# A change to a kernel

A Trainium2 kernel in raw Bass. Each change is traced through the code before it is run; then its result is given, and at the end why.

## The inputs

From the reference program:

~~~python
D_MODEL = 1024
BATCH = 1
SEQ = 512
DEPTH = 1
D_MIX = D_MODEL
D_HGRN = D_MIX // 2
HGRN_HEAD_DIM = 128
HGRN_HEADS = D_HGRN // HGRN_HEAD_DIM
HGRN_CHUNK = 64
D_ATTN = D_MIX - D_HGRN
ATTN_HEAD_DIM = 64
ATTN_HEADS = D_ATTN // ATTN_HEAD_DIM
DILATED_PATTERNS = ((128, 1), (512, 4), (2048, 16))
D_IN_PROJ = 4 * D_HGRN + 3 * D_ATTN
N_EXPERTS = 32
TOP_K = 4
D_EXPERT = D_MODEL
SWIGLU_ALPHA = 1.702
SWIGLU_LIMIT = 7.0
MOE_BLOCK = 128
NORM_EPS = 1e-6
kernel_name = 'hymba_hgrn2_dilated_moe_block'
_drawn_inputs = setup_inputs
def setup_inputs(seed: int = 0) -> dict:
    key = jax.random.key(seed)
    ks = jax.random.split(key, 16)
    f32 = jnp.float32
    nrm = lambda k, shape, scale: jax.random.normal(k, shape, f32) * scale
    return {
        'x': jax.random.normal(ks[0], (BATCH, SEQ, D_MODEL), f32),
        'norm1_g': 1.0 + nrm(ks[1], (DEPTH, D_MODEL), 0.02),
        'w_in': nrm(ks[2], (DEPTH, D_MODEL, D_IN_PROJ), D_MODEL ** -0.5),
        'hgrn_lb_logits': nrm(ks[3], (DEPTH + 1, D_HGRN), 0.5),
        'hgrn_norm_g': 1.0 + nrm(ks[4], (DEPTH, D_HGRN), 0.02),
        'attn_norm_g': 1.0 + nrm(ks[5], (DEPTH, D_ATTN), 0.02),
        'w_out': nrm(ks[6], (DEPTH, D_MIX, D_MODEL), D_MIX ** -0.5),
        'norm2_g': 1.0 + nrm(ks[7], (DEPTH, D_MODEL), 0.02),
        'router_w': nrm(ks[8], (DEPTH, D_MODEL, N_EXPERTS), D_MODEL ** -0.5),
        'router_b': nrm(ks[9], (DEPTH, N_EXPERTS), 0.01),
        'w_up': nrm(ks[10], (DEPTH, N_EXPERTS, D_MODEL, 2 * D_EXPERT), D_MODEL ** -0.5),
        'b_up': nrm(ks[11], (DEPTH, N_EXPERTS, 2 * D_EXPERT), 0.01),
        'w_down': nrm(ks[12], (DEPTH, N_EXPERTS, D_EXPERT, D_MODEL), D_EXPERT ** -0.5),
        'b_down': nrm(ks[13], (DEPTH, N_EXPERTS, D_MODEL), 0.01),
        'final_norm_g': 1.0 + nrm(ks[14], (D_MODEL,), 0.02),
    }
def setup_inputs(seed=0):
    import zlib
    import numpy as np
    out = dict(_drawn_inputs(seed))
    spreads = {}
    factors = {'hgrn_norm_g': 3.163, 'b_up': 8.0, 'b_down': 8.0, 'final_norm_g': 2.872}
    for name, (base, spread) in spreads.items():
        noise = np.random.default_rng([zlib.crc32(name.encode()), seed]).standard_normal(out[name].shape)
        drawn = base * np.exp(spread * noise) if base else spread * noise
        out[name] = __import__('jax').numpy.asarray(drawn.astype(out[name].dtype))
    for name, factor in factors.items():
        out[name] = (out[name] * factor).astype(out[name].dtype)
    return out
~~~

## The kernel

This version passes the check below. Parts that the changes do not touch are left out, as marked.

~~~python
import math
from contextlib import ExitStack
import numpy as np
import concourse.bass as bass
from concourse import mybir
F32 = mybir.dt.float32
F32R = mybir.dt.float32r
I32 = mybir.dt.int32
ALU = mybir.AluOpType
ACT = mybir.ActivationFunctionType
AX = mybir.AxisListType
P = 128
SEQ = 512
TT = SEQ // P
D = 1024
DK = D // P
# ... lines 17 to 22 left out
NE = 32
TOPK = 4
# ... lines 25 to 30 left out
MAXX = 16
# ... lines 32 to 34 left out
UPC = DK
DNC = DK // 2
NC = UPC + DNC
def shape_constants():
# ... lines 39 to 43 left out
    cols["before"] = (p < f) * 1.0
    cols["iota"] = np.broadcast_to(f, (P, P)) * 1.0
# ... lines 46 to 54 left out
    cols["chunk_go"] = np.broadcast_to((np.arange(SEQ) % CH != 0)[None, :], (P, SEQ)) * 1.0
    cols["tile_go"] = np.broadcast_to((np.arange(TT * NE) % NE != 0)[None, :], (P, TT * NE)) * 1.0
    cols["tok"] = P * np.arange(TT)[None, :] + p - SEQ
    cols["dump_row"] = np.concatenate([SEQ + p, 0 * p], 1)
    cols["expert_row"] = (p % NE == np.arange(NE + 2)[None, :]) * 1.0
    cols["item"] = np.broadcast_to(np.arange(MAXX)[None, :], (P, MAXX)) * 1.0
    at, where = 0, {}
# ... lines 62 to 65 left out
def hybrid_moe_block(nc, x, norm1_g, w_in, lb_logits, hgrn_g, attn_g, w_out, norm2_g, router_w,
# ... lines 67 to 74 left out
    with ctx:
        sems = {}
        def S(name):
            if name not in sems:
                sems[name] = ctx.enter_context(nc.semaphore(name))
            return sems[name]
        top = [16512]
        def at(name, shape, dt=F32):
            size = int(np.prod(shape[1:])) * 4
            t = nc.alloc_sbuf_tensor_at(name, shape, dt, offset=top[0])
            top[0] += -(-size // 32) * 32
            return t
        CW = max(b for _, b in where.values())
        C = at("shape_consts", [P, CW])
        def cst(name):
            a, b = where[name]
            return C[:, a:b]
        ident, ones = cst("ident"), cst("ones")
# ... lines 93 to 99 stand in the diff
        rb_row = at("rb_row", [1, NE])
        shared = top[0]
        def over(name, shape, offset, dt=F32):
            return nc.alloc_sbuf_tensor_at(name, shape, dt, offset=offset)
        X = at("x_rows", [P, TT, D])
        ht0 = top[0]
        HT = at("h_T", [P, DK, SEQ])
        wb0 = top[0]
        Wb = at("w_buf", [P, 2, DK, 512])
        fk0 = top[0]
# ... lines 110 to 112 left out
        g0 = top[0]
        G = at("gate_T", [P, HH, SEQ])
        v0 = top[0]
# ... lines 116 to 119 left out
        oa0 = top[0]
        OA = at("attn_rows", [P, TT, HALF])
        rw_sb = at("router_w_sb", [P, DK, NE])
        hg0 = top[0]
# ... lines 124 to 138 left out
        HX = over("h_high", [P, DK, SEQ], ht0, F32R)
        HL = over("h_low", [P, DK, SEQ], shared, F32R)
        WPH = over("w_in_high", [P, 4, DK, P], wb0, F32R)
        WPL = over("w_in_low", [P, 4, DK, P], wb0 + 16384, F32R)
        WPR = over("w_in_raw", [P, 2, DK, P], oa0)
        XN = over("x_scaled", [P, TT, D], fk0)
        junk = over("x_sq", [P, D], g0)
        ZR = over("zero_rows", [P, D], hg0)
        E = over("scores", [P, 2, 1280], fk0)
        PTs = over("probs_T", [P, 2, 1280], fk0 + 10240)
        osq = over("attn_sq", [P, TT, DH], fk0 + 20480)
        assert fk0 + 20480 + 1024 <= g0
        H2T = HT[:, 0:HH, :].rearrange("p k s -> p (k s)").rearrange("p (b k m) -> p b k m", b=2, m=P)
        H2 = over("h2_rows", [P, TT, D], v0)
        G2 = over("g2_rows", [P, D], v0 + 16384)
        bias_raw = over("bias_raw", [64, NF + D], v0 + 20480)
        LG = over("router_work", [P, 8, TT * NE], oa0)
        assert v0 + 20480 + 12288 <= oa0 and oa0 + 8192 <= hg0
        top[0] = hg0
        raw = [at(f"w_raw{n}", [P, NF]) for n in range(6)]
        end = max(top[0], hg0 + 46 * 1024 + 512)
        assert end <= nc.sbuf_usable_end, (end, nc.sbuf_usable_end)
        raw += [over(f"w_raw{n}", [P, NF], fk0 + (n - 6) * 8192) for n in range(6, 9)]
        raw += [over(f"w_raw{n}", [P, NF], fk0 + (n - RAW) * 8192) for n in range(9, RAW)]
        assert fk0 + 3 * 8192 <= g0
        wh = over("w_high", [P, SPL, NF], g0, F32R)
        wl = over("w_low", [P, SPL, NF], g0 + SPL * 8192, F32R)
        assert g0 + 2 * SPL * 8192 <= hg0
        top[0] = shared
# ... lines 168 to 173 stand in the diff
        ah = at("a_high", [P, DK, P], F32R)
        al0 = top[0]
        al = at("a_low", [P, DK, P], F32R)
        Y = at("y_rows", [P, D])
        SEL = at("slot_sel", [P, TT, P])
        BSU = at("bias_sel_up", [64, P], F32R)
        BSD = at("bias_sel_down", [64, P], F32R)
        IDXG = at("gather_rows", [P, 1], I32)
# ... lines 182 to 187 stand in the diff
        PS = ctx.enter_context(nc.psum_tensor("psum", [P, 8, 512], F32))
        vec_T = small[:, 0:24]
        g1c, lbc, hgc, agc = small[:, 0:8], small[:, 8:16], small[:, 16:20], small[:, 20:24]
        ss1, r1 = small[:, 24:28], small[:, 28:32]
        lbe = small[:, 32:40]
        lbm, lbz, lb, oml = small[:, 40:44], small[:, 44:48], small[:, 48:52], small[:, 52:56]
        mx, nmx = small[:, 56:64], small[:, 64:72]
        den, rden = small[:, 72:80], small[:, 80:88]
        ss2, r2 = small[:, 88:92], small[:, 92:96]
        ssa, ra = small[:, 96:128], small[:, 128:160]
        dec = small[:, 160:192]
        rtmp = small[:, 192:224]
        top8 = small[:, 224:256].rearrange("p (t n) -> p t n", n=8)
# ... lines 201 to 206 stand in the diff
            jobs += [(g, j) for j in range(4)]
        BETWEEN = ("g", "aq", "ak", "av")
        for h in range(HH):
            g = BETWEEN[h]
# ... lines 211 to 226 left out
        jobs += [("pos",)]
# ... lines 228 to 243 left out
        GROUPS = {"f": 1, "g": 3, "q": 0, "v": 2, "aq": 4, "ak": 5, "av": 6}
        GORDER = ["f", "q", "v", "g", "aq", "ak", "av"]
# ... lines 246 to 253 left out
        Tflat = PS[:, 6:8, :].rearrange("p b f -> p (b f)")
        Uflat = PS[:, 0:4, :].rearrange("p b (f two) -> p (b f) two", two=2)
        Yflat = PS[:, 4:6, :].rearrange("p b f -> p (b f)")
        raw_landed = [S(f"raw_landed{s}") for s in range(RAW)]
# ... lines 258 to 263 stand in the diff
        y_ready = S("y_ready")
        class Chunks:
            def __init__(self, reg, mul, off):
                self.reg, self.mul, self.off = reg, mul, off
# ... lines 268 to 275 left out
        CHUNKS = [("up", c) for c in range(UPC)] + [("down", c) for c in range(DNC)]
        FIRST = Chunks(0, 0, 0)
        SECOND = Chunks(0, 0, UPC)
        END = Chunks(0, 0, UPC + NC * (NE - 1))
        def main_chunks(e):
# ... lines 281 to 294 stand in the diff
            xv = x.rearrange("(t p) d -> p t d", p=P)
            for i in range(TT):
                sp.dma_start(X[:, i, :], xv[:, i, :]).then_inc(S(f"x_in{i}"), 16)
# ... lines 298 to 303 left out
            for c in range(4 * len(GORDER)):
# ... lines 305 to 312 left out
                col = GROUPS[GORDER[c // 4]] * 512 + c % 4 * P
                sp.dma_start(WPR[:, c % 2, :, :], w_in[:, col:col + P].rearrange("(k p) n -> p k n", p=P)
# ... lines 315 to 319 left out
            sp.dma_start(X[:, :, :], xv).then_inc(S("x_again"), 16)
            def load(q, n, m, e):
# ... lines 322 to 324 left out
                if kind == "up":
                    src = w_up[bass.ds(e, 1), c * P:(c + 1) * P, :].rearrange("e p n -> p (e n)")
                    dst = raw[q.slot(m, RAW)][:, :]
                else:
                    src = w_down[bass.ds(e, 1), 2 * c * P:2 * (c + 1) * P, :].rearrange("e (t p) n -> p (e t) n", p=P)
                    dst = raw[q.slot(m, RAW)][:, :].rearrange("p (t n) -> p t n", t=2)
                sp.dma_start(dst, src).then_inc(raw_landed[q.slot(m, RAW)], 16)
            def step(q, e_up, e_down, first=0):
                for n in range(first, NC):
                    e = e_up if n < UPC else e_down
                    if e is not None:
                        load(q, n, n if e_up is not None else n - UPC, e)
            freed(sp, "o", HH - 1)
            for n in range(6):
                load(FIRST, n, n, 0)
# ... lines 340 to 345 left out
            load(FIRST, 6, 6, 0)
            load(FIRST, 7, 7, 0)
            load(SECOND, 0, 0, 1)
            accv = acc_dram[0:SEQ, :].rearrange("(t p) d -> p t d", p=P)
            norv = normed_dram[0:SEQ, :].rearrange("(t p) d -> p t d", p=P)
            for i in range(TT):
                for n in range(2):
                    freed(sp, "x2", i, n)
                sp.dma_start(accv[:, i, :], X[:, i, :]).then_inc(S("rows_out"), 16)
                sp.wait_ge(S("h2_rows"), i + 1)
                sp.dma_start(norv[:, i, :], H2[:, i, :]).then_inc(S("rows_out"), 16)
            for n in range(1, 4):
                load(SECOND, n, n, 1)
            step(SECOND, 1, 0, first=4)
            with sp.Fori(2, NE) as e:
                step(main_chunks(e), e, e - 1)
            step(END, None, NE - 1)
            sp.wait_ge(S("items_ready"), 1)
            nx = sp.value_load(CNT[0:1, 0:1], min_val=0, max_val=MAXX)
            with sp.Fori(0, MAXX) as j:
                with sp.If(nx > j):
                    ex = sp.value_load(CNT[0:1, bass.ds(j + MAXX, 1)], min_val=0, max_val=NE - 1)
                    step(over_chunks(j), ex, ex)
            sp.wait_ge(blocks_added, nx + (NE + 1))
# ... lines 370 to 375 left out
                sp.dma_start(outv[:, i, :], YF[:, i, :]).then_inc(S("stored"), 16)
            sp.wait_ge(S("stored"), 16 * TT)
        @block.gpsimd
# ... lines 379 to 392 stand in the diff
                pool.indirect_dma_start(acc_dram, bass.IndirectOffsetOnAxis(IDXS[:, 0:1], 0), Y[:, :], None,
                                        compute_op=ALU.add).then_inc(acc_added, 16)
                pool.wait_ge(acc_added, (q + 1) * 16)
                pool.sem_inc(blocks_added, 1)
# ... lines 397 to 417 stand in the diff
            b = h % 2
            if h >= 2:
                full(act, "o", h - 2)
# ... lines 421 to 424 left out
            act.activation(KE[:, b, :], DD[:, :], ACT.Exp, scale=-1.0).then_inc(S("exps"), 1)
# ... lines 426 to 429 left out
        def _(act):
            act.wait_ge(S("warm"), 1)
            act.activation(warm[:, 1:2], warm[:, 0:1], ACT.Sqrt).then_inc(S("tables"), 1)
            for i in range(TT):
# ... lines 434 to 436 left out
                act.activation(junk[:, :], X[:, i, :], ACT.Square, accum_out=ss1[:, i:i + 1]).then_inc(S("ss1"), 1)
            act.wait_ge(S("mean_eps"), 1)
            root(act, r1, ss1)
            for i in range(TT // 2):
                act.wait_ge(S("r1"), 1)
                act.activation(XN[:, i, :], X[:, i, :], ACT.Copy, scale=r1[:, i:i + 1]).then_inc(S("xn"), 1)
            def w_high(c):
# ... lines 444 to 446 left out
                act.activation(WPH[:, c % 4, :, :], WPR[:, c % 2, :, :], ACT.Copy).then_inc(S("w_in_high"), 1)
# ... lines 448 to 450 left out
            for k in range(DK):
                full(act, "hT", k)
                act.activation(HX[:, k, :], bank("hT", k), ACT.Copy, scale=g1c[:, k:k + 1]).then_inc(S("h_high"), 1)
# ... lines 454 to 461 left out
            for h in range(HH):
                full(act, "q", h)
                act.activation(Q[:, h, :], bank("q", h), ACT.Copy).then_inc(free_sem("q", h), 1)
# ... lines 465 to 469 left out
            for j in range(4):
                full(act, "v", j)
                act.activation(V[:, j, :], bank("v", j), ACT.Copy).then_inc(free_sem("v", j), 1)
            for c in range(12, 16):
                w_high(c)
            def projected(h, j):
# ... lines 476 to 479 left out
                else:
                    buf = {"aq": AQ, "ak": AK, "av": AV}[g]
                    act.activation(buf[:, j, :], bank(g, j), ACT.Copy).then_inc(free_sem(g, j), 1)
# ... lines 483 to 502 left out
            for h in range(AH):
                for i in range(TT):
                    act.wait_ge(S("neg_max"), TT * h + i + 1)
                    s = E[:, h % 2, EOFF[i]:EOFF[i] + P * (i + 1)]
                    act.activation(s, s, ACT.Exp, bias=nmx[:, TT * (h % 2) + i:TT * (h % 2) + i + 1], scale=DH ** -0.5,
                                   accum_out=den[:, TT * (h % 2) + i:TT * (h % 2) + i + 1]).then_inc(S("probs"), 1)
                for c in range(3):
# ... lines 510 to 515 left out
                    act.activation(PTs[:, h % 2, lo:hi], bank("pt", h, c)[:, 0:hi - lo], ACT.Copy
# ... lines 517 to 519 left out
            for j in range(4):
                full(act, "oT", j)
                act.activation(HT[:, 4 + j, :], bank("oT", j), ACT.Copy, scale=agc[:, j:j + 1]
                               ).then_inc(free_sem("oT", j), 1)
            for i in range(TT + 1):
                if i < TT:
                    for n in range(2):
                        freed(act, "x2", i, n)
                    act.activation(H2[:, i, :], X[:, i, :], ACT.Square, accum_out=ss2[:, i:i + 1]).then_inc(S("ss2"), 1)
                    act.wait_ge(S("mean_eps"), 3 + i)
                    root(act, r2[:, i:i + 1], ss2[:, i:i + 1])
                if i:
# ... lines 532 to 534 left out
                    act.activation(H2T[:, (i - 1) % 2, 4:8, :], bank("h2T", i - 1, 1).rearrange("p (k m) -> p k m", m=P),
                                   ACT.Copy).then_inc(free_sem("h2T", i - 1, 1), 1)
            act.wait_ge(S("lg_shifted"), 1)
            act.activation(LG[:, 1, :], LG[:, 1, :], ACT.Exp).then_inc(S("lg_exp"), 1)
            act.activation(warm[:, 2:3], warm[:, 0:1], ACT.Silu).then_inc(S("tables"), 1)
            def cast(q, n, m):
# ... lines 541 to 543 left out
                act.activation(wh[:, q.slot(m, SPL), :], raw[q.slot(m, RAW)][:, :], ACT.Copy).then_inc(wh_ready, 1)
            def x_high(e, use):
                act.wait_ge(t_full, use + 1)
                act.activation(xh[:, :, :].rearrange("p k m -> p (k m)"), Tflat, ACT.Copy).then_inc(xh_ready, 1)
            def a_high(q, use):
                act.wait_ge(t_full, use + 1)
                act.activation(ah[:, :, :].rearrange("p k m -> p (k m)"), Tflat, ACT.Copy, scale=1.0 / ALPHA
                               ).then_inc(ah_ready, 1)
            def silu(q, up_chunks_end):
                act.wait_ge(chunk_used, up_chunks_end)
                if not isinstance(q, int) or q:
                    act.wait_ge(a_ready, q)
                act.activation(LN[:, :], Uflat[:, :, 1], ACT.Copy, bias=1.0).then_inc(lin_ready, 1)
                act.activation(SG[:, :], Uflat[:, :, 0], ACT.Silu, scale=ALPHA).then_inc(u_free, 1)
# ... lines 558 to 564 stand in the diff
                    if (n < UPC and up) or (n >= UPC and down):
                        cast(q, n, n if up else n - UPC)
                    if n == 1 and y:
                        gated(e - 2, e - 2, q.count(0, 0))
                    if n == 3 and down:
# ... lines 570 to 576 stand in the diff
            x_high(0, X0)
            for n in range(SPL, UPC):
                cast(FIRST, n, n)
            cast(SECOND, 0, 0)
            cast(SECOND, 1, 1)
            act.wait_ge(chunk_used, FIRST.count(UPC - 1, 1))
            x_high(1, X1)
            silu(0, FIRST.count(UPC - 1, 1))
            step(1, SECOND, True, True, False, first=2)
            with act.Fori(2, NE) as e:
                step(e, main_chunks(e), True, True, True)
            gated(NE - 2, NE - 2, END.count(0))
            a_high(NE - 1, use_a(NE - 1))
            for n in range(UPC, NC):
                cast(END, n, n - UPC)
# ... lines 592 to 594 left out
            with act.Fori(0, MAXX) as j:
                with act.If(nx > j):
                    q = over_chunks(j)
                    x_high(j, j * 3 + (OVER + 1))
                    for n in range(UPC):
                        cast(q, n, n)
                    silu(j + NE, q.count(UPC - 1, 1))
                    a_high(j + NE, j * 3 + (OVER + 2))
                    for n in range(UPC, NC):
# ... lines 604 to 611 left out
        def _(dve):
            link_count = [0]
            def link(ins):
                link_count[0] += 1
                ins.then_inc(S("dve_link"), 1)
                dve.wait_ge(S("dve_link"), link_count[0])
            def mean_eps(dst, src, n):
                dve.tensor_scalar(dst, src, 1.0 / n, EPS, ALU.mult, ALU.add).then_inc(S("mean_eps"), 1)
            roots = [0]
            def refined(r, mean, tmp):
# ... lines 622 to 624 left out
                link(dve.tensor_tensor(tmp, r, r, ALU.mult))
                link(dve.scalar_tensor_tensor(tmp, tmp, -0.5, mean, ALU.mult, ALU.mult))
                return dve.scalar_tensor_tensor(r, tmp, 1.5, r, ALU.add, ALU.mult)
            def spread(col, n):
                return col.unsqueeze(2).broadcast_to([P, col.shape[1], n])
# ... lines 630 to 633 left out
            for i in range(TT // 2, TT):
                dve.tensor_scalar(XN[:, i, :], X[:, i, :], r1[:, i:i + 1], None, ALU.mult).then_inc(S("xn_rest"), 1)
# ... lines 636 to 644 left out
            for k in range(DK):
                dve.wait_ge(S("h_high"), k + 1)
                dve.scalar_tensor_tensor(HL[:, k, :], bank("hT", k), g1c[:, k:k + 1], HX[:, k, :].bitcast(F32),
                                         ALU.mult, ALU.subtract).then_inc(free_sem("hT", k), 1)
# ... lines 649 to 658 left out
            for h in range(HH):
                freed(dve, "f", h)
                link(dve.tensor_scalar(F[:, h, :], F[:, h, :], oml[:, h:h + 1], lb[:, h:h + 1], ALU.mult, ALU.add))
                dve.tensor_scalar(K[:, h, :], F[:, h, :], -1.0, 1.0, ALU.mult, ALU.add).then_inc(S("f_ready"), 1)
# ... lines 663 to 684 left out
            def scaled(h):
# ... lines 686 to 689 left out
                for buf, by in ((QE, Q), (KE, K), (KD, K), (QB, Q)):
                    dve.tensor_tensor(buf[:, b, :], buf[:, b, :], by[:, h, :], ALU.mult).then_inc(S("qk_scaled"), 1)
# ... lines 692 to 695 left out
            for h in range(HH):
# ... lines 697 to 735 left out
                dve.tensor_scalar(RM[:, :], bank("ss", h), 1.0 / P, EPS, ALU.mult, ALU.add).then_inc(free_sem("ss", h), 1)
# ... lines 737 to 739 left out
                dve.tensor_tensor(G[:, h, :], bank("o", h), R[:, :], ALU.mult).then_inc(free_sem("o", h), 1)
# ... lines 741 to 764 left out
            for h in range(AH):
# ... lines 766 to 779 left out
                dve.tensor_tensor(OA[:, :, h * DH:(h + 1) * DH], bank("pv", h)[:, 0:TT * DH].rearrange("p (t d) -> p t d", d=DH),
                                  spread(rden[:, b:b + TT], DH), ALU.mult).then_inc(free_sem("pv", h), 1)
# ... lines 782 to 787 left out
            for h in range(AH):
                oh = OA[:, :, h * DH:(h + 1) * DH]
                dve.tensor_tensor(oh, oh, spread(ra[:, TT * h:TT * (h + 1)], DH), ALU.mult).then_inc(S("attn_read"), 1)
# ... lines 791 to 797 left out
            for i in range(TT + 2):
# ... lines 799 to 814 left out
                if i >= 2:
                    full(dve, "lg", i - 2)
                    tile = slice((i - 2) * NE, (i - 1) * NE)
                    dve.tensor_copy(LG[:, 0, tile], bank("lg", i - 2)[:, 0:NE]).then_inc(free_sem("lg", i - 2), 1)
# ... lines 819 to 827 left out
            link(dve.tensor_tensor_scan(LG[:, 4, :], cst("tile_go"), LG[:, 3, :], 0.0, ALU.mult, ALU.add))
            link(dve.tensor_reduce(rt[:, 0, :], lgv(2), AX.X, ALU.add))
            link(dve.tensor_scalar(rt[:, 0, :], rt[:, 0, :], -1.0, float(TOPK), ALU.mult, ALU.add))
            link(dve.tensor_tensor(lgv(4), lgv(4), spread(rt[:, 0, :], NE), ALU.is_le))
            link(dve.tensor_tensor(LG[:, 3, :], LG[:, 3, :], LG[:, 4, :], ALU.mult))
            link(dve.tensor_tensor(LG[:, 2, :], LG[:, 2, :], LG[:, 3, :], ALU.add))
            dve.memset(LG[:, 3, 0:NE], 0.0).then_inc(S("selected"), 1)
            dve.wait_ge(S("selected"), 1)
            dve.wait_ge(S("lg_exp"), 1)
            link(dve.tensor_tensor(LG[:, 1, :], LG[:, 1, :], LG[:, 2, :], ALU.mult))
            link(dve.tensor_reduce(rt[:, 1, :], lgv(1), AX.X, ALU.add))
            link(dve.reciprocal(rt[:, 1, :], rt[:, 1, :]))
            link(dve.memset(pos_t[:, :, :], -1.0))
            link(dve.memset(vals_t[:, :, :, :], 0.0))
            link(dve.tensor_tensor(vals_t[:, :, 0:NE, 1:2].rearrange("p t e o -> p t (e o)"), lgv(1), spread(rt[:, 1, :], NE), ALU.mult))
            full(dve, "pos")
            link(dve.scalar_tensor_tensor(LG[:, 5, :], bank("pos")[:, 0:TT * NE], 1.0, LG[:, 2, :], ALU.add, ALU.mult))
            link(dve.tensor_copy(counts, bank("pos")[:, TT * NE:TT * NE + NE]))
            link(dve.tensor_scalar(pos_t[:, :, 0:NE], lgv(5), -1.0, None, ALU.add))
            link(dve.tensor_scalar(lgv(7), pos_t[:, :, 0:NE], float(P), None, ALU.is_ge))
            link(dve.scalar_tensor_tensor(lgv(7), pos_t[:, :, 0:NE], float(2 * P), lgv(7), ALU.is_ge, ALU.add))
            link(dve.scalar_tensor_tensor(lgv(7), pos_t[:, :, 0:NE], float(3 * P), lgv(7), ALU.is_ge, ALU.add))
            link(dve.scalar_tensor_tensor(lgv(7), lgv(7), -float(P), pos_t[:, :, 0:NE], ALU.mult, ALU.add))
            link(dve.tensor_tensor(vals_t[:, :, 0:NE, 0:1].rearrange("p t e o -> p t (e o)"), spread(cst("tok"), NE), lgv(7), ALU.subtract))
            dve.wait_ge(S("rows_out"), 32 * TT)
            full(dve, "pos")
            dve.tensor_copy(CNT[:, 2:3], bank("pos")[:, 0:1]).then_inc(S("front_done"), 1)
            def overflow_items():
                cnt = counts
                ext, last = small[:, 96:128], small[:, 128:160]
                link(dve.tensor_scalar(ext, cnt, float(P), None, ALU.is_gt))
                link(dve.scalar_tensor_tensor(ext, cnt, float(2 * P), ext, ALU.is_gt, ALU.add))
                link(dve.scalar_tensor_tensor(ext, cnt, float(3 * P), ext, ALU.is_gt, ALU.add))
                link(dve.tensor_tensor_scan(last, ones[:, 0:NE], ext, 0.0, ALU.mult, ALU.add))
                before, ends = items[:, 0, :, :], items[:, 1, :, :]
                lasts = last.unsqueeze(1).broadcast_to([P, MAXX, NE])
                link(dve.tensor_tensor(before, lasts, spread(cst("item"), NE), ALU.is_le))
                link(dve.tensor_reduce(itf[:, :], before, AX.X, ALU.add))
                link(dve.tensor_tensor(ends, before, lasts, ALU.mult))
                link(dve.tensor_reduce(block_off[:, :], ends, AX.X, ALU.max))
                link(dve.scalar_tensor_tensor(block_off[:, :], block_off[:, :], -1.0, cst("item"), ALU.add, ALU.subtract))
                link(dve.tensor_scalar(block_off[:, :], block_off[:, :], float(P), None, ALU.mult))
                link(dve.tensor_copy(CNT[:, MAXX:2 * MAXX], itf[:, :]))
                link(dve.tensor_copy(CNT[:, 0:1], last[:, NE - 1:NE]))
                dve.tensor_copy(CNT[:, 1:2], last[:, NE - 1:NE]).then_inc(S("items_ready"), 1)
            def make_sel(col, offset=None):
                for i in range(TT):
                    p_col = pos_t[:, i, bass.ds(col, 1)]
                    if offset is None:
                        ins = dve.tensor_scalar(SEL[:, i, :], cst("iota"), p_col, None, ALU.is_equal)
# ... lines 878 to 890 stand in the diff
                                  wh[:, q.slot(m, SPL), :].bitcast(F32), ALU.subtract).then_inc(wl_ready, 1)
            def x_low(g, use):
                dve.wait_ge(xh_ready, g + 1)
                dve.tensor_tensor(xl[:, :, :].rearrange("p k m -> p (k m)"), Tflat,
                                  xh[:, :, :].rearrange("p k m -> p (k m)").bitcast(F32), ALU.subtract).then_inc(t_free, 1)
            def a_low(q):
                dve.wait_ge(ah_ready, q + 1)
                dve.scalar_tensor_tensor(al[:, :, :].rearrange("p k m -> p (k m)"), Tflat, 1.0 / ALPHA,
                                         ah[:, :, :].rearrange("p k m -> p (k m)").bitcast(F32), ALU.mult, ALU.subtract
                                         ).then_inc(t_free, 1)
# ... lines 901 to 930 stand in the diff
                        x_low(e + 1, None)
# ... lines 932 to 964 stand in the diff
                    ex = dve.value_load(CNT[0:1, bass.ds(j + MAXX, 1)], min_val=0, max_val=NE - 1)
# ... lines 966 to 972 stand in the diff
                    for n in range(UPC):
                        split(q, n)
                    swiglu(j + NE)
# ... lines 976 to 982 stand in the diff
                mean_eps(ss1[:, i:i + 1], ss1[:, i:i + 1], D)
                link(refined(r1[:, i:i + 1], ss1[:, i:i + 1], rtmp[:, 0:1]))
                dve.scalar_tensor_tensor(YF[:, i, :], XF[:, i, :], r1[:, i:i + 1], GF[:, :], ALU.mult, ALU.mult
                                         ).then_inc(S("out_ready"), 1)
        @block.tensor
        def _(pe):
# ... lines 989 to 1009 left out
            def project(g, j):
                c = 4 * GORDER.index(g) + j
                rows = g in ("v", "av")
                pe.wait_ge(S("w_in_low"), c - j + 4 if rows else c + 1)
                o = begin(g, j)
                for k in range(DK):
                    if c == 0:
                        freed(pe, "hT", k)
                    for h_part, w_part in ((HL, WPH), (HX, WPH), (HX, WPL)):
                        if rows:
                            ins = pe.matmul(blocks_of(o), h_part[:, k, j * P:(j + 1) * P], w_part[:, :, k, :],
                                            start=(k == 0 and h_part is HL), stop=(k == DK - 1 and w_part is WPL))
                        else:
                            ins = pe.matmul(o, w_part[:, j, k, :], h_part[:, k, :],
                                            start=(k == 0 and h_part is HL), stop=(k == DK - 1 and w_part is WPL))
# ... lines 1025 to 1159 left out
            o = begin("pos")
            sel = LG[:, 2, :].rearrange("p (t e) -> p t e", e=NE)
            counts_of = o[:, 0:(TT + 1) * NE].rearrange("p (t e) -> p t e", e=NE)
            pe.matmul(o[:, 0:(TT + 1) * NE], cst("before"), LG[:, 2:4, :].rearrange("p n e -> p (n e)")[:, 0:(TT + 1) * NE],
                      start=True, stop=False, skip_group_check=True)
            for t in range(TT):
# ... lines 1166 to 1177 stand in the diff
                pe.wait_ge(t_free, use)
                for k in range(DK):
                    ins = pe.transpose(T[:, k, :], XG[:, k * P:(k + 1) * P], ident)
                ins.then_inc(t_full, 1)
            def a_transposed(q, use):
                pe.wait_ge(a_ready, q + 1)
                pe.wait_ge(t_free, use)
                for k in range(DK):
                    ins = pe.transpose(T[:, k, :], GL[:, k * P:(k + 1) * P], ident)
                ins.then_inc(t_full, 1)
            def products(o, high, low, w_high, w_low, width, last):
                for x_part, w_part in ((low, w_high), (high, w_high), (high, w_low)):
                    for j in range(width // 512):
                        ins = pe.matmul(o[:, j, :], x_part, w_part[:, j * 512:(j + 1) * 512], start=False,
                                        stop=(last and x_part is high and w_part is w_low))
                return ins
            def up(ordinal, q, bias_ordinal, x_use):
                pe.wait_ge(bsu_ready, bias_ordinal + 1)
                pe.wait_ge(t_free, x_use + 1)
                if not isinstance(ordinal, int) or ordinal:
                    pe.wait_ge(u_free, ordinal)
                for j in range(4):
                    pe.matmul(U[:, j, :], BSU[:, :], bias_hl[:, j * 512:(j + 1) * 512], start=True, stop=False)
# ... lines 1201 to 1204 left out
            def down(ordinal, a_use):
                pe.wait_ge(bsd_ready, ordinal + 1)
                pe.wait_ge(t_free, a_use + 1)
                if not isinstance(ordinal, int) or ordinal:
# ... lines 1209 to 1211 left out
            def down_chunk(q, m, c, last=False):
                pe.wait_ge(wl_ready, q.count(m, 1))
                s = q.slot(m, SPL)
                for t in range(2):
                    k = 2 * c + t
                    ins = products(Yp, ah[:, k, :], al[:, k, :], wh[:, s, t * D:(t + 1) * D], wl[:, s, t * D:(t + 1) * D],
                                   D, last and t == 1)
# ... lines 1219 to 1232 stand in the diff
                    a_transposed(e - 1, use_a(e - 1))
                if has_down:
                    down(e - 1, use_a(e - 1))
                for c in range(DNC):
                    if has_down:
                        ins = down_chunk(q, (UPC if has_up else 0) + c, c, c == DNC - 1)
                        ins.then_inc(chunk_used, 1)
# ... lines 1240 to 1246 stand in the diff
            with pe.Fori(2, NE) as e:
                step(e, main_chunks(e), True, True)
            step(NE, END, False, True)
            pe.wait_ge(S("items_ready"), 1)
            nx = pe.value_load(CNT[0:1, 0:1], min_val=0, max_val=MAXX)
            with pe.Fori(0, MAXX) as j:
# ... lines 1253 to 1259 stand in the diff
                        up_chunk(q, c, c, c == UPC - 1).then_inc(chunk_used, 1)
                    a_transposed(j + NE, j * 3 + (OVER + 2))
                    down(j + NE, j * 3 + (OVER + 2))
                    for c in range(DNC):
                        down_chunk(q, UPC + c, c, c == DNC - 1).then_inc(chunk_used, 1)
# ... lines 1265 to 1278 left out
~~~

## The check

Each version is built for the chip and then run in the instruction-level simulator with its race detector on. The run must end, and the outputs must be finite and agree with the reference within bounds. A version can fail by a data race, a semaphore race, a deadlock, NaN or inf, wrong values, a read of memory that it has not written, or a refusal by the build. The simulator fills memory that was never written with NaN and refuses most reads of bytes that still belong to an earlier tile.

## Change 1, to the kernel above

~~~diff
--- before.py
+++ after.py
@@ -93,7 +93,8 @@
         bias_hl = at("bias_hl", [64, NF + D], F32R)
         pos_t = at("pos_t", [P, TT, NE + 2])
         vals_t = at("vals_t", [P, TT, NE + 2, 2])
-        slot_t = at("slot_t", [P, NE + 2, 2])
+        row_t = at("row_t", [P, NE + 2], I32)
+        gate_t = at("gate_t", [P, NE + 2])
         block_off = at("block_off", [P, MAXX])
         small = at("small", [P, 320])
         CNT = at("counts_i", [P, 2 * MAXX + 8], I32)
@@ -168,6 +169,7 @@
         XG = at("gathered", [P, D])
         xh = at("x_high", [P, DK, P], F32R)
         xl = at("x_low", [P, DK, P], F32R)
+        gl0 = top[0]
         GL = at("glu", [P, D])
         LN = at("lin", [P, D])
         SG = at("sig", [P, D])
@@ -182,6 +184,9 @@
         IDXS = at("scatter_rows", [P, 1], I32)
         assert top[0] <= fk0 - 3 * 8192
         items = over("item_work", [P, 2, MAXX, NE], al0)
+        TA = over("turn_sel", [P, TT, TOPK, P], gl0 + 4096)
+        TB = over("turn_vals", [P, TOPK, TT, NE, 2], gl0)
+        TW = over("turn_work", [P, 2, TT * NE], al0)
         XF = over("final_rows", [P, TT, D], shared)
         GF = over("final_g_rows", [P, D], shared + 16384)
         YF = over("final_out", [P, TT, D], shared + 16384 + 4096)
@@ -201,6 +206,7 @@
         rt = small[:, 256:264].rearrange("p (a t) -> p a t", t=TT)
         itf = small[:, 264:280]
         warm = small[:, 280:283]
+        turn_pos = small[:, 96:112].rearrange("p (k t) -> p k t", t=TT)
         counts = small[:, 288:320]
         jobs = [("vec",)] + [("hT", k) for k in range(DK)]
         for g in ("f", "q", "v"):
@@ -258,6 +264,7 @@
         wh_ready, wl_ready, chunk_used = S("wh_ready"), S("wl_ready"), S("chunk_used")
         t_full, t_free = S("t_full"), S("t_free")
         sel_ready, idxg_ready, idxs_ready = S("sel_ready"), S("idxg_ready"), S("idxs_ready")
+        slot_ready, turns_ready = S("slot_ready"), S("turns_ready")
         gathered, acc_added, blocks_added = S("gathered"), S("acc_added"), S("blocks_added")
         xh_ready, ah_ready, bsu_ready, bsd_ready = S("xh_ready"), S("ah_ready"), S("bsu_ready"), S("bsd_ready")
         u_free, lin_ready, lin_clipped, a_ready = S("u_free"), S("lin_ready"), S("lin_clipped"), S("a_ready")
@@ -281,14 +288,12 @@
             return Chunks(e, NC, UPC - NC)
         def over_chunks(j):
             return Chunks(j, NC, NC * NE)
-        SEL0, SEL1, X0, SEL2, X1 = range(5)
+        SEL0, X0, TURNS, X1 = range(4)
         def use_a(e):
-            return e * 3 + 5
-        def use_sel(e):
-            return e * 3 - 3
+            return e * 2 + 4
         def use_x(e):
-            return e * 3 + 1
-        OVER = 5 + 3 * (NE - 1) + 1
+            return e * 2 + 1
+        OVER = use_x(NE) + 2
         block = ctx.enter_context(nc.Block())
         @block.sync
         def _(sp):
@@ -379,14 +384,18 @@
         def _(pool):
             pool.memset(warm[:, 0:1], 1.0).then_inc(S("warm"), 1)
             pool.memset(ZR[:, :], 0.0).then_inc(S("zero_rows"), 1)
-            def gather(g, x_before):
+            def gather(g, col, x_before):
+                if x_before is not None:
+                    pool.wait_ge(gathered, g * 16)
+                    pool.wait_ge(t_full, x_before + 1)
+                pool.sem_inc(S("rows_wanted"), 1)
+                pool.tensor_copy(IDXG[:, 0:1], row_t[:, bass.ds(col, 1)]).then_inc(idxg_ready, 1)
                 pool.wait_ge(idxg_ready, g + 1)
-                if x_before is not None:
-                    pool.wait_ge(t_full, x_before + 1)
                 pool.sem_inc(S("gathers_begun"), 1)
                 pool.indirect_dma_start(XG[:, :], None, normed_dram, bass.IndirectOffsetOnAxis(IDXG[:, 0:1], 0)
                                         ).then_inc(gathered, 16)
-            def scatter(q):
+            def scatter(q, col):
+                pool.tensor_copy(IDXS[:, 0:1], row_t[:, bass.ds(col, 1)]).then_inc(idxs_ready, 1)
                 pool.wait_ge(y_ready, q + 1)
                 pool.wait_ge(idxs_ready, q + 1)
                 pool.sem_inc(S("scatters_begun"), 1)
@@ -397,21 +406,25 @@
             pool.wait_ge(S("zeros_out"), 32)
             pool.wait_ge(S("rows_out"), 32 * TT)
             pool.sem_inc(blocks_added, 1)
-            gather(0, None)
-            gather(1, X0)
-            gather(2, X1)
-            gather(3, use_x(2))
+            pool.wait_ge(slot_ready, 1)
+            gather(0, 0, None)
+            pool.wait_ge(turns_ready, 1)
+            gather(1, 1, X0)
+            gather(2, 2, X1)
+            gather(3, 3, use_x(2))
             with pool.Fori(2, NE) as e:
-                scatter(e - 2)
-                gather(e + 2, use_x(e + 1))
-            scatter(NE - 2)
-            scatter(NE - 1)
+                scatter(e - 2, e - 2)
+                gather(e + 2, e + 2, use_x(e + 1))
+            scatter(NE - 2, NE - 2)
+            scatter(NE - 1, NE - 1)
             pool.wait_ge(S("items_ready"), 1)
             nx = pool.value_load(CNT[0:1, 0:1], min_val=0, max_val=MAXX)
             with pool.Fori(0, MAXX) as j:
                 with pool.If(nx > j):
-                    gather(j + NE + 2, None)
-                    scatter(j + NE)
+                    pool.wait_ge(slot_ready, j + 2)
+                    pool.wait_ge(gathered, (j + (NE + 2)) * 16)
+                    gather(j + NE + 2, 0, None)
+                    scatter(j + NE, 0)
         def root(act, r, mean):
             act.activation(r, mean, ACT.Sqrt).then_inc(S("root"), 1)
         def hgrn_exps(act, h):
@@ -558,7 +571,7 @@
             def gated(q, column, down_chunks_end):
                 act.wait_ge(chunk_used, down_chunks_end)
                 act.wait_ge(blocks_added, q + 1)
-                act.activation(Y[:, :], Yflat, ACT.Copy, scale=slot_t[:, bass.ds(column, 1), 1:2].rearrange("p a b -> p (a b)")
+                act.activation(Y[:, :], Yflat, ACT.Copy, scale=gate_t[:, bass.ds(column, 1)]
                                ).then_inc(y_ready, 1)
             def step(e, q, up, down, y, first=0):
                 for n in range(first, NC):
@@ -570,7 +583,7 @@
                         a_high(e - 1, use_a(e - 1))
                     if n == 10 and up:
                         silu(e, q.count(UPC - 1, 1))
-                        x_high(e + 1, use_x(e + 1) if down else X1)
+                        x_high(e + 1, use_x(e + 1))
             act.wait_ge(S("front_done"), 1)
             for n in range(SPL):
                 cast(FIRST, n, n)
@@ -878,13 +891,37 @@
                     else:
                         ins = dve.tensor_scalar(SEL[:, i, :], cst("iota"), p_col, offset, ALU.subtract, ALU.is_equal)
                     ins.then_inc(sel_ready, 1)
-            def slot_rows(g, use, col, before=True):
+            def slot_rows(use, col):
                 dve.wait_ge(t_full, use + 1)
-                if before:
-                    dve.wait_ge(gathered, g * 16)
-                dve.tensor_tensor(IDXG[:, 0:1], Tflat[:, 0:1], cst("dump_row")[:, 0:1], ALU.add).then_inc(idxg_ready, 1)
-                dve.tensor_tensor(slot_t[:, bass.ds(col, 1), :].rearrange("p a b -> p (a b)"), Tflat[:, 0:2], cst("dump_row"), ALU.add
-                                  ).then_inc(t_free, 1)
+                dve.tensor_tensor(row_t[:, bass.ds(col, 1)], Tflat[:, 0:1], cst("dump_row")[:, 0:1], ALU.add
+                                  ).then_inc(slot_ready, 1)
+                dve.tensor_copy(gate_t[:, bass.ds(col, 1)], Tflat[:, 1:2]).then_inc(t_free, 1)
+            def turn_values():
+                sel, pos = LG[:, 2, :], LG[:, 7, :]
+                link(dve.tensor_scalar(pos, LG[:, 5, :], -1.0, None, ALU.add))
+                link(dve.tensor_tensor_scan(LG[:, 4, :], cst("tile_go"), sel, 0.0, ALU.mult, ALU.add))
+                for k in range(TOPK):
+                    mine = TW[:, k % 2, :]
+                    link(dve.scalar_tensor_tensor(mine, LG[:, 4, :], float(k + 1), sel, ALU.is_equal, ALU.mult))
+                    grid = mine.rearrange("p (t e) -> p t e", e=NE)
+                    dve.tensor_tensor(TB[:, k, :, :, 0:1].rearrange("p t e o -> p t (e o)"), grid,
+                                      vals_t[:, :, 0:NE, 0:1].rearrange("p t e o -> p t (e o)"), ALU.mult)
+                    dve.tensor_tensor(TB[:, k, :, :, 1:2].rearrange("p t e o -> p t (e o)"), grid,
+                                      vals_t[:, :, 0:NE, 1:2].rearrange("p t e o -> p t (e o)"), ALU.mult)
+                    link(dve.tensor_tensor(mine, mine, pos, ALU.mult))
+                    link(dve.tensor_reduce(turn_pos[:, k, :], grid, AX.X, ALU.add))
+            def turn_sels():
+                for i in range(TT):
+                    for k in range(TOPK):
+                        ins = dve.tensor_scalar(TA[:, i, k, :], cst("iota"), turn_pos[:, k, i:i + 1], None, ALU.is_equal)
+                ins.then_inc(S("turn_sels"), 1)
+            def turn_rows():
+                dve.wait_ge(t_full, TURNS + 1)
+                rows = Tflat[:, 0:2 * NE].rearrange("p (e two) -> p e two", two=2)
+                dump = cst("dump_row")[:, 0:1]
+                dve.tensor_copy(row_t[:, NE:NE + 2], dump.broadcast_to([P, 2]))
+                dve.tensor_scalar(row_t[:, 1:NE], rows[:, 1:NE, 0], dump, None, ALU.add).then_inc(turns_ready, 1)
+                dve.tensor_copy(gate_t[:, 1:NE], rows[:, 1:NE, 1]).then_inc(t_free, 1)
             def split(q, m):
                 dve.wait_ge(wh_ready, q.count(m, 1))
                 dve.tensor_tensor(wl[:, q.slot(m, SPL), :], raw[q.slot(m, RAW)][:, :],
@@ -901,30 +938,21 @@
             def bias_row(buf, col, done):
                 dve.tensor_scalar(buf[:, :], ones[0:64, :], cst("expert_row")[0:64, bass.ds(col, 1)], None, ALU.mult
                                   ).then_inc(done, 1)
-            def scatter_rows(q, col):
-                dve.wait_ge(blocks_added, q + 1)
-                dve.tensor_copy(IDXS[:, 0:1], slot_t[:, bass.ds(col, 1), 0:1].rearrange("p a b -> p (a b)")).then_inc(idxs_ready, 1)
             def swiglu(q):
                 dve.wait_ge(lin_ready, q + 1)
                 dve.tensor_scalar(LN[:, :], LN[:, :], LIMIT + 1.0, 1.0 - LIMIT, ALU.min, ALU.max).then_inc(lin_clipped, 1)
                 dve.wait_ge(u_free, q + 1)
                 dve.wait_ge(lin_clipped, q + 1)
                 dve.scalar_tensor_tensor(GL[:, :], SG[:, :], SILU_LIMIT, LN[:, :], ALU.min, ALU.mult).then_inc(a_ready, 1)
-            def step(e, q, up, down, y, first=0):
+            def step(e, q, up, down, first=0):
                 for n in range(first, NC):
                     if (n < UPC and up) or (n >= UPC and down):
                         split(q, n if up else n - UPC)
-                    if n == 0 and y:
-                        scatter_rows(e - 2, e - 2)
-                    if n == 2 and up:
-                        make_sel(e + 2)
-                        if not y:
-                            overflow_items()
+                    if n == 2 and first:
+                        overflow_items()
                     if n == 3 and down:
                         a_low(e - 1)
                         bias_row(BSD, e - 1, bsd_ready)
-                    if n == 6 and up:
-                        slot_rows(e + 2, use_sel(e + 2) if down else SEL2, e + 2)
                     if n == 9 and up:
                         bias_row(BSU, e + 1, bsu_ready)
                     if n == 10 and up:
@@ -932,33 +960,30 @@
                     if n == 11 and up:
                         swiglu(e)
             make_sel(0)
-            slot_rows(0, SEL0, 0, before=False)
             bias_row(BSU, 0, bsu_ready)
-            make_sel(1)
+            slot_rows(SEL0, 0)
             split(FIRST, 0)
-            slot_rows(1, SEL1, 1)
             split(FIRST, 1)
+            turn_values()
             x_low(0, X0)
-            for n in range(2, UPC):
+            split(FIRST, 2)
+            turn_sels()
+            for n in range(3, UPC):
                 split(FIRST, n)
-                if n == 2:
-                    make_sel(2)
-                if n == 6:
-                    slot_rows(2, SEL2, 2)
+                if n == 4:
+                    turn_rows()
             split(SECOND, 0)
             split(SECOND, 1)
             bias_row(BSU, 1, bsu_ready)
             x_low(1, X1)
             swiglu(0)
-            step(1, SECOND, True, True, False, first=2)
+            step(1, SECOND, True, True, first=2)
             with dve.Fori(2, NE) as e:
-                step(e, main_chunks(e), True, True, True)
-            scatter_rows(NE - 2, NE - 2)
+                step(e, main_chunks(e), True, True)
             a_low(NE - 1)
             bias_row(BSD, NE - 1, bsd_ready)
             for n in range(UPC, NC):
                 split(END, n - UPC)
-            scatter_rows(NE - 1, NE - 1)
             nx = dve.value_load(CNT[0:1, 0:1], min_val=0, max_val=MAXX)
             with dve.Fori(0, MAXX) as j:
                 with dve.If(nx > j):
@@ -966,7 +991,7 @@
                     q = over_chunks(j)
                     dve.wait_ge(blocks_added, j + NE + 1)
                     make_sel(ex, block_off[:, bass.ds(j, 1)])
-                    slot_rows(j + NE + 2, j * 3 + OVER, 0)
+                    slot_rows(j * 3 + OVER, 0)
                     bias_row(BSU, ex, bsu_ready)
                     bias_row(BSD, ex, bsd_ready)
                     x_low(j + NE + 1, None)
@@ -976,7 +1001,6 @@
                     a_low(j + NE)
                     for n in range(UPC, NC):
                         split(q, n)
-                    scatter_rows(j + NE, 0)
             dve.wait_ge(S("gf_in"), 16)
             for i in range(TT):
                 dve.wait_ge(S("ssf"), i + 1)
@@ -1166,12 +1190,20 @@
                 ins = pe.matmul(counts_of[:, t + 1:, :], ones, sel[:, t:t + 1, :].broadcast_to([P, TT - t, NE]), start=False,
                                 stop=(t == TT - 1), skip_group_check=True)
             ins.then_inc(full_sem("pos"), 1)
-            def select(g, use, col):
-                pe.wait_ge(sel_ready, g * TT + TT)
+            def select(n, use, col):
+                pe.wait_ge(sel_ready, n * TT + TT)
                 pe.wait_ge(t_free, use)
                 for i in range(TT):
                     ins = pe.matmul(Tflat[:, 0:2], SEL[:, i, :], vals_t[:, i, bass.ds(col, 1), :].rearrange("p a b -> p (a b)"),
                                     start=(i == 0), stop=(i == TT - 1))
+                ins.then_inc(t_full, 1)
+            def turns():
+                pe.wait_ge(S("turn_sels"), 1)
+                pe.wait_ge(t_free, TURNS)
+                for i in range(TT):
+                    for k in range(TOPK):
+                        ins = pe.matmul(Tflat[:, 0:2 * NE], TA[:, i, k, :], TB[:, k, i, :, :].rearrange("p e o -> p (e o)"),
+                                        start=(i + k == 0), stop=(i + k == TT + TOPK - 2))
                 ins.then_inc(t_full, 1)
             def x_transposed(g, use):
                 pe.wait_ge(gathered, (g + 1) * 16)
@@ -1219,14 +1251,14 @@
                 return ins
             def step(e, q, has_up, has_down):
                 if has_up:
-                    up(e, q, e, use_x(e) if not isinstance(e, int) or e > 1 else (X0, X1)[e])
+                    up(e, q, e, use_x(e))
                     for c in range(UPC):
                         ins = up_chunk(q, c, c, c == UPC - 1)
                         ins.then_inc(chunk_used, 1)
                         if c == 1 and has_down:
                             a_transposed(e - 1, use_a(e - 1))
-                        if c == 4:
-                            select(e + 2, use_sel(e + 2) if has_down else SEL2, e + 2)
+                        if c == 2 and not has_down:
+                            turns()
                         if c == 6 and not has_down:
                             x_transposed(e + 1, X1)
                 else:
@@ -1240,7 +1272,6 @@
                     if c == 0 and has_up and has_down:
                         x_transposed(e + 1, use_x(e + 1))
             select(0, SEL0, 0)
-            select(1, SEL1, 1)
             x_transposed(0, X0)
             step(0, FIRST, True, False)
             step(1, SECOND, True, True)
@@ -1253,7 +1284,7 @@
                 with pe.If(nx > j):
                     ex = pe.value_load(CNT[0:1, bass.ds(j + MAXX, 1)], min_val=0, max_val=NE - 1)
                     q = over_chunks(j)
-                    select(j + NE + 2, j * 3 + OVER, ex)
+                    select(j + 1, j * 3 + OVER, ex)
                     x_transposed(j + NE + 2, j * 3 + (OVER + 1))
                     up(j + NE, q, j + NE + 1, j * 3 + (OVER + 1))
                     for c in range(UPC):
~~~

### Trace

1. The hunks in order.
 - `slot_t` is split into int32 `row_t` and fp32 `gate_t`.
 - `gl0` is marked before `GL`.
 - Overlays `TA`, `TB` (at `gl0`) and `TW` (at `al0`) appear, with `turn_pos` in `small[96:112]`.
 - Semaphores `slot_ready`, `turns_ready`, `turn_sels`, `rows_wanted` are new.
 - T-use numbering goes from 3 to 2 per expert.
 - Pool builds `IDXG` and `IDXS` itself; scalar scales by `gate_t`.
 - `slot_rows` shrinks, `turn_values/turn_sels/turn_rows` are added, and `scatter_rows` and the per-expert `make_sel` go.
 - PE gains `turns()` and `select` gets a new ordinal.

2. Space. `slot_t` took 34*2*4=272, padded to 288. The two new tensors take 136 each, padded to 160, so 320 in all: +32 bytes below `shared`. Offsets relative to `shared` do not move. The total cannot be formed, because the width of `C` is left out.

3. Overlay sizes. `XG`, `xh`, `xl` take 12288, so `gl0=shared+12288`. `TB` is 4*4*32*2*4=4096 bytes, exactly `GL`. `TA` is 4*4*128*4=8192 bytes, exactly `LN` plus `SG`. `TW` is 1024 bytes inside `al`.

4. Who owned those bytes before? `GL` lies on `X` row 3. `LN` and `SG` are `HT[:,0:4]`, the `H2T` area. `al` is in `HT[:,6:8]`, the attention input of the output projection. DVE waited `rows_out` at 32*TT before `front_done`, so `X` is stored. It also waited `full(dve, "lg", i - 2)` and "pos", which follow PE's reads of `HT`. The new writes come later in DVE's program.

5. Is `LG` still intact in `turn_values`? `oa0` is at least `v0+32768`, thus at least `g0+40960`. With V, AQ, AK, AV of 8192 each it would be exactly that, and `hg0` would be `g0+50176`, so SPL is at most 3. For SPL=3, `wl` slots 0 and 1 end at `g0+40960`; slot 2 lands on `LG`. `split(FIRST, 0)` and `split(FIRST, 1)` precede `turn_values()`, and `split(FIRST, 2)` follows it. The scalar casts write `wh`, which ends at `g0+24576`. `LG` survives by that placement.

6. Values. `LG[2]` is the 0/1 selection, `LG[5]` is (pos+1)*sel. The new `pos` is -1 where unselected. The scan with `tile_go` restarts at each 32 experts, so it reads 1..4 at the chosen experts. `mine` is one-hot per token. `turn_pos` sums to the chosen expert's position, 0 included. `TA[i,k]` matches position to `iota`, and positions of 128 or more match nothing, as `make_sel(e)` did. Summing 16 products gives one token per (slot, expert). An empty slot gives 0, and adding `dump_row` 512+p gives the dump row. A filled slot gives tok-slot, where the addend restores the token number.

7. Links. Each reader of `mine`, `LG[4]`, `LG[7]` and `turn_pos` follows a linked producer. The two `TB` writes are unlinked; does PE see them? Their only reader waits `turn_sels`, incremented by the last of 16 later DVE instructions. The Trainium skill's tensor-engine page describes the vector queue as strict FIFO, and linked waits after each k already stand behind these writes. For k=3 the following linked multiply and reduce come after them on the same pipe, then a whole `split`.

8. The PE group. `start=(i + k == 0)` holds only at (0,0); `stop=(i+k==6)` only at (3,3). Output is 64 columns of bank 6. The moving operand `TB[:, k, i]` is 64 contiguous floats. No other group is open in bank 6, and with `t_free>=2` waited the two earlier uses of `T` have been read.

9. T uses by hand: SEL0=0, X0=1, TURNS=2, X1=3, use_a(0)=4, use_x(2)=5, use_a(1)=6, use_x(3)=7. PE order is select, x0, turns (step 0, c=2), x1 (c=6), a0 (step 1, c=1), x2: equal. Middle e=10: a9 at 22, x11 at 23. Last: e=31 gives a30 at 64 and x32 at 65, then a31 at 66. `OVER`=67 is next, then three per overflow item. Each use has one `t_free`: `gate_t` copies, `x_low`, `a_low`.

10. Deadlock in step 0? PE turns waits `turn_sels`, issued after `split(FIRST,2)`, which needs no turn result. Chunk 2 has already incremented `chunk_used` to 3. DVE runs splits 3 and 4, needing casts 3 and 4; these need at most three used chunks. `turn_rows` then waits `t_full` 3, provided by turns. Pool gets `turns_ready` and gathers 1; x1 waits `gathered` 32 and `t_free` 3. No cycle appears.

11. Removed waits. Old `slot_rows` held `gathered, g * 16` before overwriting `IDXG`. `gather` now waits it when `x_before` is given, and the overflow path waits `(j+34)*16`. Gather ordinals 0..3 and 4..33 make 34, so overflow starts at 34, agreeing. `XG` reuse: gather 1 waits `t_full` 2, gather 2 waits 4, gather 3 waits 6, gather 4 waits 8. In overflow, `slot_ready` j+2 depends on select j+1, which follows the previous transposes on PE.

12. `scatter_rows` had `blocks_added, q + 1`. Pool's previous scatter ends with `pool.wait_ge(acc_added, (q + 1) * 16)`, so the next `IDXS` copy is after that DMA. Its own DMA waits `idxs_ready, q + 1`. Pool copy to DMA is fenced for `IDXG` too, by `idxg_ready`.

13. `row_t` coverage: column 0 from `slot_rows`, 1..31 and 32..33 from `turn_rows`. Gather columns reach e+2=33, which is written. The unincremented copy of columns 32 and 33 precedes the `turns_ready` instruction on the FIFO. `gate_t` 1..31 reaches scalar through `t_free` 3, PE x1 and `chunk_used`. Overflow rewrites column 0 only after `blocks_added, j + NE + 1`, hence after the prior scatter. For j=0 that is 33 = 1+32.

14. `SEL` ordinals: `make_sel(0)` gives 4, overflow j gives 4*(j+2); `select(j + 1)` waits exactly that. Its overwrite follows the same `blocks_added` wait.

15. When are `TA` and `TB` reclaimed? `silu(0)` waits eight chunks; turns precedes chunk 3 on PE and matmuls complete in order. `swiglu(0)` waits `lin_ready` before `GL`. `overflow_items` reuses `small[96:128]` and `al0` at step 1, n=2, behind `turn_sels` on DVE; `a_low(0)` follows at n=3.

16. Operands. Pool touches only SBUF; `turn_rows` has one PSUM tensor and an SBUF scalar, writing int32 to SBUF. `gate_t` gives a [P,1] scale. Row numbers below 640 convert exactly.

17. Forecast: a pass. The riskiest access is the `LG` read beside `wl` slot 2, closed by `split(FIRST, 2)` standing after `turn_values()`. What stays open is the 32-byte growth, the semaphore total, and left-out lines.

Verdict before the run: it passes the check (chance of passing: 84 in 100).

### Result

The version passed the check. It also gave the right result on a Trainium2 chip.

## Why change 1 passed

A near version failed with a data race:

~~~text
RaceCondition: Single-core race (core 0)
WRITE(item_work_130) without proper synchronization with prior op READ(a_low_123) which is PE instruction #1494, but this WRITE is only synchronized with PE instructions through #1492.
Prior Instruction I-4524 :  PE Matmult out=[dt.float32@psum_set+2560:[[4096, 128], [1, 512]]] in=[dt.float32r@w_high_114_set+4608:[[6144, 128], [1, 512]], dt.float32r@a_low_123_set+256:[[1024, 128], [1, 128]]] start_tensor_calc=False stop_tensor_calc=False tile_size=(128, 128) tile_position=(0, 0) 
[cut]
~~~

From that version to this one:

~~~diff
--- before.py
+++ after.py
@@ -389,4 +389,5 @@
                     pool.wait_ge(gathered, g * 16)
                     pool.wait_ge(t_full, x_before + 1)
+                pool.sem_inc(S("rows_wanted"), 1)
                 pool.tensor_copy(IDXG[:, 0:1], row_t[:, bass.ds(col, 1)]).then_inc(idxg_ready, 1)
                 pool.wait_ge(idxg_ready, g + 1)
@@ -898,5 +899,4 @@
             def turn_values():
                 sel, pos = LG[:, 2, :], LG[:, 7, :]
-                toks = spread(cst("tok"), NE)
                 link(dve.tensor_scalar(pos, LG[:, 5, :], -1.0, None, ALU.add))
                 link(dve.tensor_tensor_scan(LG[:, 4, :], cst("tile_go"), sel, 0.0, ALU.mult, ALU.add))
@@ -905,5 +905,6 @@
                     link(dve.scalar_tensor_tensor(mine, LG[:, 4, :], float(k + 1), sel, ALU.is_equal, ALU.mult))
                     grid = mine.rearrange("p (t e) -> p t e", e=NE)
-                    dve.tensor_tensor(TB[:, k, :, :, 0:1].rearrange("p t e o -> p t (e o)"), grid, toks, ALU.mult)
+                    dve.tensor_tensor(TB[:, k, :, :, 0:1].rearrange("p t e o -> p t (e o)"), grid,
+                                      vals_t[:, :, 0:NE, 0:1].rearrange("p t e o -> p t (e o)"), ALU.mult)
                     dve.tensor_tensor(TB[:, k, :, :, 1:2].rearrange("p t e o -> p t (e o)"), grid,
                                       vals_t[:, :, 0:NE, 1:2].rearrange("p t e o -> p t (e o)"), ALU.mult)
@@ -948,4 +949,6 @@
                     if (n < UPC and up) or (n >= UPC and down):
                         split(q, n if up else n - UPC)
+                    if n == 2 and first:
+                        overflow_items()
                     if n == 3 and down:
                         a_low(e - 1)
@@ -976,5 +979,4 @@
             swiglu(0)
             step(1, SECOND, True, True, first=2)
-            overflow_items()
             with dve.Fori(2, NE) as e:
                 step(e, main_chunks(e), True, True)
~~~

The place most easily broken is the memory that `items = over("item_work", [P, 2, MAXX, NE], al0)` shares with `al`: 2*16*32*4 = 4096 bytes, all of `al` (8*128*4 = 4096). PE reads `al` as the stationary operand of the down products. In the passing version `if n == 2 and first:` runs `overflow_items()` in `step(1, SECOND, True, True, first=2)`, before `a_low(e - 1)` at n == 3 fills `al` for the first time. All the work of `overflow_items` is then earlier in DVE's program than the first value PE reads there as `al`, and `ah_ready`/`t_free` order that value for PE.

The near version called `overflow_items()` after `step(1, ...)`. By then `a_low(0)` had filled `al` and PE's down chunks were reading it, and no wait in `overflow_items` covers the last of those reads. The message names this pair: WRITE(item_work_130) against READ(a_low_123), PE instruction #1494, ordered only through #1492. The printed Matmult has `w_high` and `a_low` as inputs, the low-by-high product of `down_chunk`.

The kernel before the change was protected the same way: `if not y: overflow_items()` stood inside `if n == 2 and up:`. The deciding rule, that overlaid bytes need an ordered wait between a PE read and a DVE write, comes from the message and agrees with the Trainium skill's overview of independent engines.

The trace in hindsight. Step 15 holds the deciding fact: `overflow_items` works at `al0` at n=2 and "a_low(0) follows at n=3". It does not say that PE's down products read `al`, or that a later call would collide with them, and step 17 ranks the `LG` read as riskiest instead. Step 2's total, step 5's buffer sizes (hedged as "would be") and step 10's cast waits rest on left-out lines. The pass settles the doubts left open in step 17 about growth, semaphore total and unseen lines for this build; the separate chip result shows a right result there too.

To carry over. When a change moves a helper that writes an overlay, check its new place against the first write of the buffer beneath it and against the other engine's reads of that buffer, here `items` over `al` with PE reading.
